# A change to a kernel

A Trainium2 kernel in raw Bass. Each change is traced through the code before it is run; then its result is given, and at the end why.

## The inputs

From the reference program:

~~~python
D_MODEL = 1024
BATCH = 1
SEQ = 512
DEPTH = 2
DEC_BATCH = 8
DEC_SEQ = 16
PAST_LEN = 128
CHUNK = 64
N_EVEN = (DEPTH + 1) // 2
N_ODD = DEPTH // 2
N_HEADS = 8
N_KV_HEADS = 2
Q_PER_KV = N_HEADS // N_KV_HEADS
HEAD_DIM = 64
ATTN_WIDTH = N_HEADS * HEAD_DIM
KV_WIDTH = N_KV_HEADS * HEAD_DIM
WINDOW = 128
WINDOW_CHUNKS = WINDOW // CHUNK
N_BUCKETS = 32
MAX_DISTANCE = 128
CONV_WIDTH = D_MODEL // 2
CONV_K = 3
IN_WIDTH = ATTN_WIDTH + 2 * KV_WIDTH + 3 * CONV_WIDTH
MIX_WIDTH = ATTN_WIDTH + CONV_WIDTH
SPLIT_POINTS = (ATTN_WIDTH, ATTN_WIDTH + KV_WIDTH, ATTN_WIDTH + 2 * KV_WIDTH,
                ATTN_WIDTH + 2 * KV_WIDTH + CONV_WIDTH, ATTN_WIDTH + 2 * KV_WIDTH + 2 * CONV_WIDTH)
POOL_SIZES = (2, 4, 8, 16)
POOL_GROUPS = len(POOL_SIZES)
POOL_GROUP = D_MODEL // POOL_GROUPS
POOL_MAX = max(POOL_SIZES)
D_FF = 2816
EPS = 1e-6
NEG = -1e30
kernel_name = "hybrid_streaming_encoder_step"
_drawn_inputs = setup_inputs
def setup_inputs(seed: int = 0) -> dict:
    key = jax.random.key(seed)
    ks = jax.random.split(key, 20)
    f32 = jnp.float32
    def nrm(k, shape, s):
        return s * jax.random.normal(k, shape, f32)
    lc = min(WINDOW, PAST_LEN)
    return {
        "x_prompt": nrm(ks[0], (BATCH, SEQ, D_MODEL), 1.0),
        "x_sample": nrm(ks[1], (DEC_BATCH, DEC_SEQ, D_MODEL), 1.0),
        "cache_attn_k": nrm(ks[2], (N_EVEN, DEC_BATCH, lc, N_KV_HEADS, HEAD_DIM), 1.0),
        "cache_attn_v": nrm(ks[3], (N_EVEN, DEC_BATCH, lc, N_KV_HEADS, HEAD_DIM), 1.0),
        "cache_conv": nrm(ks[4], (N_EVEN, DEC_BATCH, CONV_K - 1, CONV_WIDTH), 1.0),
        "cache_pool": nrm(ks[5], (N_ODD, DEC_BATCH, POOL_MAX - 1, D_MODEL), 1.0),
        "norm_g": 1.0 + nrm(ks[6], (DEPTH, 3, D_MODEL), 0.05),
        "ffn_w_gate": nrm(ks[7], (DEPTH, 2, D_MODEL, D_FF), D_MODEL ** -0.5),
        "ffn_w_up": nrm(ks[8], (DEPTH, 2, D_MODEL, D_FF), D_MODEL ** -0.5),
        "ffn_w_down": nrm(ks[9], (DEPTH, 2, D_FF, D_MODEL), D_FF ** -0.5),
        "mix_w_in": nrm(ks[10], (N_EVEN, D_MODEL, IN_WIDTH), D_MODEL ** -0.5),
        "mix_w_out": nrm(ks[11], (N_EVEN, MIX_WIDTH, D_MODEL), MIX_WIDTH ** -0.5),
        "conv_w": nrm(ks[12], (N_EVEN, CONV_K, CONV_WIDTH), CONV_K ** -0.5),
        "attn_sinks": nrm(ks[13], (N_EVEN, N_HEADS), 0.5),
        "rel_bias_table": nrm(ks[14], (N_BUCKETS, N_HEADS), 0.5),
        "pool_w": nrm(ks[15], (N_ODD, POOL_GROUPS, POOL_GROUP, POOL_GROUP), POOL_GROUP ** -0.5),
        "pool_scale": 1.0 + nrm(ks[16], (N_ODD, D_MODEL), 0.1),
        "final_norm_g": 1.0 + nrm(ks[17], (D_MODEL,), 0.05),
    }
def setup_inputs(seed=0):
    import zlib
    import numpy as np
    out = dict(_drawn_inputs(seed))
    spreads = {}
    factors = {'attn_sinks': 35.656, 'rel_bias_table': 2.917}
    for name, (base, spread) in spreads.items():
        noise = np.random.default_rng([zlib.crc32(name.encode()), seed]).standard_normal(out[name].shape)
        drawn = base * np.exp(spread * noise) if base else spread * noise
        out[name] = __import__('jax').numpy.asarray(drawn.astype(out[name].dtype))
    for name, factor in factors.items():
        out[name] = (out[name] * factor).astype(out[name].dtype)
    return out
~~~

## The kernel

This version passes the check below. Parts that the changes do not touch are left out, as marked.

~~~python
from contextlib import ExitStack
import numpy as np
import concourse.bass as bass
from concourse import mybir
F32 = mybir.dt.float32
F32R = mybir.dt.float32r
ACT = mybir.ActivationFunctionType
ALU = mybir.AluOpType
AX = mybir.AxisListType
P = 128
D_MODEL, D_FF = 1024, 2816
SEQ, STREAMS, T_NEW = 512, 8, 16
TOKENS = SEQ + STREAMS * T_NEW
HALF = TOKENS // 2
KT = D_MODEL // P
# ... lines 16 to 34 left out
IN_CHUNK = {"ffn0": 0, "mix": 22, "ffn1": 31, "ffn2": 53, "pool": 75, "ffn3": 76}
SPLIT_CHUNK = {"ffn0": 0, "mix": 4, "ffn1": 13, "ffn2": 17, "pool": 21, "ffn3": 22}
IN_UNIT = {"ffn0": 0, "mix": 8, "ffn1": 26, "ffn2": 34, "ffn3": 42}
OUT_UNIT = {"ffn0": 0, "mix": 64, "ffn1": 80, "ffn2": 144, "pool": 208, "ffn3": 224}
OUT_CHUNK = {"ffn0": 0, "mix": 32, "ffn1": 40, "ffn2": 72, "ffn3": 104}
OUT_LANDED = {"ffn0": (0, 16), "mix": (256, 48), "ffn1": (448, 16), "ffn2": (704, 16), "ffn3": (960, 16)}
FFN_INDEX = {"ffn0": 0, "ffn1": 1, "ffn2": 2, "ffn3": 3}
NORM = {"ffn0": 0, "mix": 1, "ffn1": 2, "ffn2": 3, "pool": 4, "ffn3": 5, "end": 6}
SPLIT_NORM = {0: 0, 1: 1, 2: 2, 3: 3, 5: 4}
ROWS_NORM = {4: 0, 6: 1}
FFN_PHASE = ("ffn0", "ffn1", "ffn2", "ffn3")
AFTER = {"ffn0": "mix", "mix": "ffn1", "ffn1": "ffn2", "ffn2": "pool", "pool": "ffn3", "ffn3": "end"}
# ... lines 47 to 53 left out
ROW_TURNS = [(0, 0, P), (1, 0, P), (2, 0, P // 2), (2, P // 2, P), (3, 0, P), (4, 0, P)]
ATTN_FROM = 3
def first_half_count(m):
    return 8 if m in (0, 5) else 14
def landed(n):
    return 32 * (n // 2 + 1) + (32 if n >= IN_CHUNK["mix"] + 1 else 0)
def out_order(g, i):
    return ((0, 0), (1, 0), (0, 1), (1, 1)) if i == 0 or (g, i) == (3, 3) else ((0, 0), (0, 1), (1, 0), (1, 1))
def first_k(phase):
    return 8 if phase == "mix" else GROUPS[0]
def wait(eng, sem, value):
    if not isinstance(value, int) or value > 0:
        eng.wait_ge(sem, value)
# ... lines 67 to 79 left out
def pooling_bands():
    out = np.zeros((P, 2 * len(POOL_SIZES), BAND), np.float32)
    r, c = np.arange(P)[:, None], np.arange(P)[None, :]
    for i, w in enumerate(POOL_SIZES):
        near = (c - r >= 0) & (c - r < w)
        own, first = near / w - (r == c), near / np.minimum(c + 1, w) - (r == c)
        for at, matrix in ((0, own), (P + 16, first)):
            out[:, 2 * i, at:at + P] = matrix
            out[:, 2 * i, at + P:at + P + HIST] = (P + c[:, :HIST] - r < w) / w
# ... lines 89 to 91 left out
def build(nc, ins, outs):
# ... lines 93 to 98 left out
    with ExitStack() as stack:
        keep = stack.enter_context
        def sbuf(name, shape, dt=F32):
            return keep(nc.sbuf_tensor(name, shape, dt))
        def over(name, shape, at, dt=F32):
            return nc.alloc_sbuf_tensor_at(name, shape, dt, offset=at)
        base = -(-nc.sbuf_base // 32) * 32
        x = sbuf("x", [P, KT, TOKENS])
        xg_hi = sbuf("xg_hi", [P, KT, TOKENS], F32R)
        xg_lo = sbuf("xg_lo", [P, KT, TOKENS], F32R)
        in_hi = sbuf("in_hi", [P, 2, 2, 8, P], F32R)
        in_lo = sbuf("in_lo", [P, 2, 2, 8, P], F32R)
        in_raw = sbuf("in_raw", [P, 2, 2, 8, P])
        XG_HI, XG_LO, W_HI, W_LO = (base + 20480 + i for i in (0, 20480, 40960, 57344))
        ss = sbuf("ss", [P, 2, HALF])
# ... lines 114 to 119 stand in the diff
        sink_s = sbuf("sink_s", [P, 1])
        row_rstd = sbuf("row_rstd", [P, 8])
        stats = sbuf("stats", [P, 3, 4])
        arena = -(-nc.sbuf_base // 32) * 32
        A_HI, A_LO = arena + 24832, arena + 24832 + 20480
        OUT_HI = arena + 68352 + 2560
# ... lines 126 to 174 left out
        x_nat = over("x_nat", [P, 5, D_MODEL], arena)
        squares = over("squares", [P, 2, D_MODEL], A_HI + 768)
        sq_sums = over("sq_sums", [P, 2, 5], A_LO + 2080)
        factors = over("factors", [P, 5, P], A_LO + 2144)
        norm_nat = over("norm_nat", [V_REST, P], A_LO)
        rest_nat = over("rest_nat", [V_ROWS - V_REST, P], A_LO + 1568)
        y_nat = over("y_nat", [P, 5, D_MODEL], arena)
# ... lines 182 to 184 left out
        h_rows = over("h_rows", [P, 5, D_MODEL], arena)
        h_hist = over("h_hist", [STREAMS * HIST, D_MODEL], arena + 20480)
        bands = over("bands", [P, KT, TOKENS], XG_HI)
        xg = over("xg", [P, KT, TOKENS], XG_LO)
        psum = keep(nc.psum_tensor("psum", [P, 8, 512], F32))
        def sem(name):
            return keep(nc.semaphore(name))
# ... lines 192 to 199 left out
        in_hi_done, in_split = sem("in_hi_done"), sem("in_split")
        out_hi_done, out_split = sem("out_hi_done"), sem("out_split")
        in_mm, in_read = sem("in_mm"), sem("in_read")
        gate_scaled, silu_done, hidden_done, hidden_hi, hidden_lo = (
            sem("gate_scaled"), sem("silu_done"), sem("hidden_done"), sem("hidden_hi"), sem("hidden_lo"))
# ... lines 205 to 210 stand in the diff
        vec_turned, vec_ready = sem("vec_turned"), sem("vec_ready")
        x_turned, x_ready = sem("x_turned"), sem("x_ready")
        line_mm, line_ready = sem("line_mm"), sem("line_ready")
        u_done, tap1_done, tail_kept = sem("u_done"), sem("tap1_done"), sem("tail_kept")
        kv_turned, kv_copied = sem("kv_turned"), sem("kv_copied")
# ... lines 216 to 232 left out
        def cols(half, lo=0, hi=HALF):
            return slice(half * HALF + lo, half * HALF + hi)
# ... lines 235 to 242 left out
        def row_stats(part):
            return [(slice(0, P), slice(0, 2)), (slice(0, 64), slice(2, 3))] if part == 0 else [(slice(0, P), slice(2, 5))]
        def sums_bank(r, part):
            return 0 if (r, part) == (0, 1) else 6
# ... lines 247 to 265 left out
        def weight_slots(tensor, lo, hi):
            return tensor[:].rearrange("p j t (h k) c -> p (j t h) (k c)", h=2)[:, lo:hi]
        def raw_blocks(slot, lo, hi):
            return in_raw[:, slot].rearrange("p t (h k) c -> p (t h) (k c)", h=2)[:, lo:hi]
# ... lines 270 to 288 left out
        for name, high, half, made in (("B11", 0, 0, b11_f), ("T1", 0, 1, b12_f), ("B21", 1, 0, b21_f), ("B22", 1, 1, b22_f)):
# ... lines 290 to 293 left out
        def _(sp):
# ... lines 295 to 306 left out
            def load_mix_in(c):
                n = IN_CHUNK["mix"] + c
# ... lines 309 to 311 left out
                if kind == "q":
                    for g in range(2):
                        for t in range(2):
                            at = g * 256 + (2 * j + t) * 64
                            sp.dma_start(in_raw[:, slot, t, :, g * 64:g * 64 + 64], wi[:, :, at:at + 64]).then_inc(in_landed[slot], 16)
                    return
                at = {"kv": (512, 640), "conv": (1280 + 128 * j, 1792 + 128 * j), "gate": (768 + 256 * j, 896 + 256 * j)}[kind]
                for t in range(2):
                    sp.dma_start(in_raw[:, slot, t], wi[:, :, at[t]:at[t] + P]).then_inc(in_landed[slot], 16)
            def load_mix_out(d):
                slot = d % 2
                wait(sp, out_split, OUT_CHUNK["mix"] + d - 1)
# ... lines 324 to 367 left out
            for tile, lo in ((2, 64), (3, 0), (4, 0)):
                load_x(tile, (lo, P), (0, D_MODEL), 3)
# ... lines 370 to 392 left out
            sp.wait_ge(kv_stored, 16 * 4)
            sp.wait_ge(rows_stored, 16 * 9)
        @block.tensor
        def _(pe):
            def product(dst, w_hi, w_lo, v_hi, v_lo, first, last):
                pe.matmul(dst, w_hi, v_hi, start=first, stop=False)
# ... lines 399 to 406 stand in the diff
                for tile, lo, hi in (((0, 0, P), (1, 0, P), (2, 0, 64)), ((2, 64, P), (3, 0, P), (4, 0, P)))[part]:
                    last = pe.matmul(psum[:, 6 + part, at:at + hi - lo], mean_w[lo:hi], factors[lo:hi, tile, lo:hi], start=True, stop=True)
                    at += hi - lo
                last.then_inc(mean_mm, 1)
            def row_sums(r, part):
                m = NORM[("pool", "end")[r]]
                wait(pe, ss_done, 16 * (m - 1) + (16 if part else 14))
                tokens = [(0, 0, P), (1, 0, P), (2, 0, P // 2)] if part == 0 else [(2, 0, P), (3, 0, P), (4, 0, P)]
                for tile, lo, hi in tokens:
                    last = pe.matmul(psum[lo:hi, sums_bank(r, part), tile:tile + 1],
                                     ss[:].rearrange("p a t -> p (a t)")[:, tile * P + lo:tile * P + hi],
                                     mean_w[:, 0:1], start=True, stop=True)
                last.then_inc(row_sums_mm, 1)
            def turn_rows(r, i):
                tile, _, hi = ROW_TURNS[i]
                wait(pe, xg_done, 16 * r + (14 if i < 3 else 15))
                if r == 0 and i == 3:
                    pe.wait_ge(row_rms_done, 2)
                before = i if r == 0 and i >= 3 else i - 1
                wait(pe, rows_left, 6 * r + before)
# ... lines 427 to 433 left out
            def turn_x(i):
# ... lines 435 to 437 left out
                at = 0
                for tile, lo, hi in (((0, 0, 128), (1, 0, 128), (2, 0, 64)), ((2, 64, 128), (3, 0, 128), (4, 0, 128)))[half]:
                    last = pe.transpose(psum[:, turn_bank(i), at:at + hi - lo], x_nat[lo:hi, tile, d * P:d * P + P], ident[lo:hi, lo:hi])
                    at += hi - lo
# ... lines 442 to 453 left out
            def between_first(q):
                def between(t, k):
                    if q == 1:
                        if (t, k) == (0, 1):
                            pe.wait_ge(start_landed[3], 16 * 3)
                        if (t, k) == (0, 0):
                            pe.wait_ge(vec_landed, 16 * 3)
                            pe.wait_ge(vec_ready, 1)
                            rest = V_ROWS - V_REST
                            pe.transpose(psum[:, 7, V_REST:V_ROWS], rest_nat[:, :], ident[0:rest, 0:rest]).then_inc(vec_turned, 1)
                            pe.wait_ge(const_landed, 32)
                            pe.matmul(psum[0:8, 6, 0:LINE], table[:, :], one_hot[:, :], start=True, stop=True).then_inc(line_mm, 1)
                        if k % 2 == 1:
                            turn_x(8 + 4 * t + k // 2)
                    if q == 2 and (t, k) == (0, 0):
                        pe.wait_ge(xg_lo_done, 2 * KT)
                        pe.wait_ge(x_ready, 2 * KT)
                    if q == 2 and (t, k) == (0, 1):
                        pe.wait_ge(line_ready, 1)
                        start_factor(0)
                    if q == 3 and (t, k) == (0, 4):
                        pe.wait_ge(vec_ready, 2)
                        start_factor(1)
                return between
# ... lines 478 to 490 left out
            def xg_ready(m, half):
                wait(pe, xg_lo_done, 16 * SPLIT_NORM[m] + (16 if half else first_half_count(m)))
# ... lines 493 to 500 left out
            def part(bank, slot, b):
                hi, lo, _ = block_parts[b]
                w_hi, w_lo = (weight_slots(w, slot, slot + 1)[:, 0].rearrange("p (k c) -> p k c", k=4) for w in (in_hi, in_lo))
                for k in range(4):
                    end = product(psum[:, bank, 0:HALF], w_hi[:, k], w_lo[:, k], hi[:, k], lo[:, k], k == 0, k == 3)
                end.then_inc(prod_mm, 1)
            def fast_in(s, fresh, used):
                for p, (b, bank) in enumerate(zip(PRODUCTS, PRODUCT_BANK)):
                    if p in (0, 2, 4, 6):
                        pe.wait_ge(fast_split, 4 * s + p // 2 + 1)
                    if fresh is not None:
                        pe.wait_ge(block_lo, 7 * fresh + BLOCKS.index(b) + 1)
                    if p == 0:
                        wait(pe, p1_done, s)
                    elif s > 0:
                        pe.wait_ge(evac_done, 7 * (s - 1) + (1, 2, 3, 5, 6, 7)[p - 1])
# ... lines 517 to 522 stand in the diff
                for pair in range(PLAIN // 2):
                    for q, (j, half) in enumerate(((0, 0), (1, 0), (0, 1), (1, 1))):
# ... lines 525 to 538 stand in the diff
                        fast_in(fast_chunk(index, f), index if f == PLAIN else None, OUT_UNIT[phase] + 16 * g)
                    hidden = 44 * index + 2 * (f0 + gk)
                    rows = ROWS_NORM.get(NORM[after]) if g == 3 else None
                    for i in range(4):
                        for q, (j, half) in enumerate(out_order(g, i)):
                            turning = rows is not None and (i, q) == (3, 3)
# ... lines 545 to 553 left out
                                if g and i == 0 and (j, half) == (1, 0) and k == 0:
                                    pe.wait_ge(evac_done, 7 * fast_chunk(index, f0 + gk - 1) + 7)
                                if turning and k == gk - 2:
                                    turn_rows(rows, 2)
                            out_unit(OUT_CHUNK[phase] + 8 * g + 2 * i + j, j, gk, OUT_UNIT[phase] + 16 * g + 4 * i + q, half,
                                     (f_out_hi, f_out_lo), (f_hi, f_lo), before_k, out_banks(g, i))
            pe.wait_ge(mean_ready, 1)
            def keep_busy(n):
                for _ in range(n):
                    pe.matmul(psum[:, 1, 0:P], mean_w[:], mean_w[:], start=True, stop=True)
            keep_busy(WARM[0])
            pe.wait_ge(pool_ready, 1)
            pe.wait_ge(norm_landed, 16)
            pe.transpose(psum[:, 7, 0:V_REST], norm_nat[:, :], ident[0:V_REST, 0:V_REST]).then_inc(vec_turned, 1)
            pe.wait_ge(start_landed[0], 16 * 3)
            turn_x(0)
            turn_x(1)
            keep_busy(WARM[1])
            pe.wait_ge(start_landed[1], 16 * 3)
# ... lines 573 to 578 left out
            def scores(t):
                wait(pe, scores_biased, t)
                if t == 0:
                    pe.wait_ge(in_read, IN_UNIT["mix"] + 4)
                if t == 4:
                    pe.wait_ge(in_read, IN_UNIT["mix"] + 6)
# ... lines 585 to 603 left out
            def turn_probs(t):
# ... lines 605 to 607 left out
                if t < NCHUNK:
                    for c3 in range(min(t + 1, 3)):
                        for pair in range(2):
                            at = (c3 % 2 * 2 + pair) * P
                            last = pe.transpose(psum[:, 6 + c3 // 2, at:at + P], probs_both[:, pair, c3].rearrange("p v k -> p (v k)"), ident[:, :])
# ... lines 613 to 636 left out
            def attention_step(i):
                if 0 <= i - 1 < ATTN_UNITS:
                    turn_probs(i - 1)
                if 0 <= i < ATTN_UNITS:
                    scores(i)
            for step, (c, half) in enumerate(MIX_UNITS):
# ... lines 643 to 650 stand in the diff
                    pe.wait_ge(rstd_done, 4)
                    pe.wait_ge(v_cleared, 1)
                    for c8 in range(NCHUNK):
                        last = pe.transpose(psum[:, 6 + c8 // 4, (c8 % 4) * P:(c8 % 4 + 1) * P],
                                            v_t[:, c8 * CHUNK:c8 * CHUNK + P], ident[:, :])
                    last.then_inc(kv_turned, 1)
# ... lines 657 to 659 left out
                if step == 3:
# ... lines 661 to 669 left out
                if step == 4:
# ... lines 671 to 674 left out
                if step > ATTN_FROM:
                    if step == ATTN_FROM + 2:
                        pe.wait_ge(cache_copied, 3)
                    attention_step(step - ATTN_FROM - 1)
# ... lines 679 to 686 left out
            for p, (d, half) in enumerate(PAIRED):
# ... lines 688 to 690 left out
                out_unit(OUT_CHUNK["mix"] + d, d, 8, OUT_UNIT["mix"] + p, half, (out_hi, out_lo), (a_hi, a_lo))
            ffn("ffn1", 1)
            ffn("ffn2", 2)
            def band(i):
# ... lines 695 to 708 left out
                own, first = (bands[:, 2 * g, HALF + at:HALF + at + P + HIST] for at in (0, P + 16))
# ... lines 710 to 715 left out
                for q, (rows, matrix, at) in enumerate(parts):
                    last = pe.matmul(dst[:, at:at + matrix.shape[1]], rows, matrix, start=(q == 0), stop=(q == len(parts) - 1), skip_group_check=True)
# ... lines 718 to 739 left out
                    pool_product(i - 3)
            ffn("ffn3", 3)
            turn_rows(1, 3)
            row_sums(1, 1)
            turn_rows(1, 4)
# ... lines 745 to 750 stand in the diff
            def row_rms(r, part):
                act.wait_ge(row_sums_mm, 2 * r + part + 1)
                bank = sums_bank(r, part)
                for rows, c in row_stats(part):
                    last = act.activation(row_rstd[rows, c], psum[rows, bank, c], ACT.Sqrt, bias=eps[rows, 0:1])
                last.then_inc(row_rms_done, 1)
            def rows_out(r, i):
                tile, lo, hi = ROW_TURNS[i]
                act.wait_ge(rows_turned, 6 * r + i + 1)
                act.wait_ge(row_rstd_done, 2 * (r + 1) + (1 if i < 3 else 2))
                act.activation((h_rows, y_nat)[r][lo:hi, tile, 0:512], psum[lo:hi, 2 * rows_pair(r, i)], ACT.Copy,
                               scale=row_rstd[lo:hi, tile:tile + 1]).then_inc(rows_left, 1)
            def square(i, tile, lo, hi, b):
                columns = slice(0, D_MODEL) if b is None else slice(512 * b, 512 * b + 512)
                wait(act, squared, i - 1)
                act.activation(squares[lo:hi, i % 2, columns], x_nat[lo:hi, tile, columns], ACT.Square,
                               accum_out=sq_sums[lo:hi, b or 0, tile:tile + 1]).then_inc(squared, 1)
            def start_rms(part):
                if part == 0:
# ... lines 770 to 772 left out
                for rows, c in row_stats(part):
                    last = act.activation(row_rstd[rows, c], sq_sums[rows, 0, c], ACT.Sqrt, bias=eps[rows, 0:1], scale=1.0 / D_MODEL)
                last.then_inc(rms_done, 1)
            def first_hi(t, b):
                act.activation(in_hi[:, 0, t, 4 * b:4 * b + 4], in_raw[:, 0, t, 4 * b:4 * b + 4], ACT.Copy).then_inc(in_hi_done if b else first_hi_done, 1)
            def in_hi_tile(slot, t):
                act.activation(in_hi[:, slot, t], in_raw[:, slot, t], ACT.Copy).then_inc(in_hi_done, 1)
# ... lines 780 to 783 left out
            def out_hi_split(to, d, value, k, used):
                act.wait_ge(out_landed[d % 2], value)
                wait(act, out_mm, used)
                act.activation(to[:, d % 2, 0:k], out_raw[:, d % 2, 0:k], ACT.Copy).then_inc(out_hi_done, 1)
            def fast_hi_split(to, src):
                act.activation(weight_slots(in_hi, *to), src, ACT.Copy).then_inc(fast_hi, 1)
            def block_split(name):
                hi, _, made = block_parts[name]
                act.activation(hi[:], made[:], ACT.Copy).then_inc(block_hi, 1)
            def toward_norm(m, p, d, half, v):
                act.wait_ge(x_updated, v + 1)
                wait(act, ss_done, 16 * (m - 1) + p - 1)
                act.activation(sq(p % 2), x[:, d, cols(half)], ACT.Square).then_inc(sq_done, 1)
                if m in SPLIT_NORM:
                    act.activation(xg_hi[:, d, cols(half)], x[:, d, cols(half)], ACT.Copy,
                                   scale=vec[:, bass.ds(8 * m + d, 1)]).then_inc(xg_hi_done, 1)
            def start_high(i):
                half, d = i // 8, i % 8
                act.wait_ge(x_turned, i + 1)
                act.activation(xg_hi[:, d, cols(half)], psum[:, turn_bank(i), 0:HALF], ACT.Copy, scale=vec[:, d:d + 1]).then_inc(xg_hi_done, 1)
            def start_copy(i):
                half, d = i // 8, i % 8
                wait(act, xg_lo_done, i + 1)
                act.activation(x[:, d, cols(half)], psum[:, turn_bank(i), 0:HALF], ACT.Copy).then_inc(x_ready, 1)
            def start_tile(i):
                half, d = i // 8, i % 8
                act.wait_ge(x_turned, i + 1)
                act.activation(x[:, d, cols(half)], psum[:, turn_bank(i), 0:HALF], ACT.Copy).then_inc(x_ready, 1)
# ... lines 812 to 856 left out
            def hidden_split(i, half, done, b):
                act.wait_ge(hidden_done, done)
                act.activation(f_hi[:, i, cols(half)], f_t2[b], ACT.Copy).then_inc(hidden_hi, 1)
            def ffn(phase, index):
                after = AFTER[phase]
                for pair in range(PLAIN // 2):
                    for q in range(4):
                        u = 44 * index + 4 * pair + q
                        plain = 8 * index + 4 * pair + q
# ... lines 866 to 871 stand in the diff
                        act.activation(t1[:, q % 2], t1[:, q % 2], ACT.Silu).then_inc(silu_done, 1)
                        hidden_split(2 * pair + q % 2, q // 2, u + 1, q % 2)
                        if pair == 0 and index == 0 and q == 1:
                            out_hi_split(f_out_hi, 0, 16, GROUPS[0], 0)
                            out_hi_split(f_out_hi, 1, 16, GROUPS[0], 0)
                        if pair == 0 and q >= 2 and index:
# ... lines 878 to 884 left out
                for g, gk in enumerate(GROUPS):
                    f0 = sum(GROUPS[:g])
                    for f in range(f0, f0 + gk) if g else ():
# ... lines 888 to 894 left out
                        act.activation(p1[:, :], psum[:, 0, 0:HALF], ACT.Copy).then_inc(p1_done, 1)
# ... lines 896 to 905 left out
                    rows = ROWS_NORM.get(NORM[after]) if g == 3 else None
                    for i in range(4):
                        v = OUT_UNIT[phase] + 16 * g + 4 * i
                        for q in range(4):
# ... lines 910 to 915 left out
                            if half:
                                if i == 3 and g == 3:
                                    if after not in ("mix", "end"):
# ... lines 919 to 923 left out
                            if g == 3:
                                toward_norm(NORM[after], 4 * i + q, 2 * i + j, half, v + q)
# ... lines 926 to 948 left out
            act.activation(vec[:, 0:V_REST], psum[:, 7, 0:V_REST], ACT.Copy).then_inc(vec_ready, 1)
# ... lines 950 to 978 left out
            act.activation(vec[:, V_REST:], psum[:, 7, V_REST:V_ROWS], ACT.Copy).then_inc(vec_ready, 1)
            act.wait_ge(line_mm, 1)
            act.activation(line[:, :], psum[0:8, 6, 0:LINE], ACT.Copy).then_inc(line_ready, 1)
# ... lines 982 to 987 left out
            for i, (tile, lo) in enumerate(((2, 64), (3, 0), (4, 0))):
                square(6 + i, tile, lo, P, None)
# ... lines 990 to 1006 left out
            def copy_probs(t):
                act.wait_ge(probs_turned, t + 1)
                if t < NCHUNK:
                    first = min(t + 1, 2)
                    last = act.activation(probs_t0[:, 0:first].rearrange("p c a q -> p (c a q)"), psum[:, 6, 0:256 * first], ACT.Copy)
                    rest = 0 if t < 2 else P
                else:
                    act.activation(probs_t0[:, 0].rearrange("p a q -> p (a q)"), psum[:, 6, 0:2 * P], ACT.Copy)
                    rest = T_NEW
                if rest:
                    last = act.activation(probs_t1[0:rest].rearrange("p a q -> p (a q)"), psum[0:rest, 7, 0:2 * P], ACT.Copy)
                last.then_inc(probs_copied, 1)
            def attn_out(t):
                act.wait_ge(values_mm, t + 1)
                for dst, src in attn_views(t, a_hi):
                    last = act.activation(dst, src, ACT.Copy)
# ... lines 1023 to 1031 left out
            def split_weights(step):
                if step >= 0 and MIX_UNITS[step][1]:
                    act.wait_ge(in_mm, IN_UNIT["mix"] + step + 1)
                    in_hi_split(IN_CHUNK["mix"] + MIX_UNITS[step][0] + 2)
            branch = 0
            conv = 0
            for step, (c, half) in enumerate(MIX_UNITS):
# ... lines 1039 to 1044 stand in the diff
                    act.wait_ge(u_done, conv + 1)
                    for dst, src in conv_views(j, half, 0):
                        last = act.activation(dst, src, ACT.Copy, scale=vec[:, V_CONV + j:V_CONV + j + 1])
                    last.then_inc(tap0_done, 1)
                    conv += 1
                if kind == "gate":
                    if branch == 0:
                        act.wait_ge(kv_stored, 16 * 4)
                    for t in range(2):
                        act.wait_ge(branch_done, branch + 1)
                        act.activation(a_hi[:, 4 + 2 * j + t, cols(half)], t2[:, t], ACT.Copy).then_inc(branch_hi, 1)
                        branch += 1
                if step == 2:
# ... lines 1058 to 1060 left out
                    act.activation(v_both[64:128, 0:4, 64:128], first[64:128, :, 64:128], ACT.Copy)
                    act.activation(v_both[0:64, 0:3, 0:64], first[0:64, 1:4, 0:64], ACT.Copy).then_inc(kv_copied, 1)
                    act.activation(v_both[64:128, 4:8, 64:128], second[64:128, :, 64:128], ACT.Copy)
                    act.activation(v_both[0:64, 3:7, 0:64], second[0:64, :, 0:64], ACT.Copy)
                    act.activation(kv_rows[:, 3], second[:, 3], ACT.Copy).then_inc(kv_copied, 1)
                    act.wait_ge(kv_turned, 2)
                    act.activation(v_both[0:64, 7, 0:64], psum[0:64, 4, 384 + 0:384 + 64], ACT.Copy)
                    act.activation(kv_rows[:, 0:3], psum[:, 4, 0:384].rearrange("p (a b) -> p a b", a=3), ACT.Copy).then_inc(kv_copied, 1)
                if step == 3:
                    act.wait_ge(vs_turned, 1)
                    act.activation(vs_nat[:, :], psum[0:T_NEW, 6:8].rearrange("p a (b c) -> p (a b) c", b=4), ACT.Copy).then_inc(cache_copied, 1)
                    act.wait_ge(cconv_turned, 1)
                    act.activation(conv_hist[:, :, :], psum[:, 4, 0:64].rearrange("p (a b) -> p a b", a=4), ACT.Copy).then_inc(cache_copied, 1)
                if step == 4:
                    act.wait_ge(ck_turned, 1)
                    act.activation(ck_t[:, :], psum[:, 6:8].rearrange("p a (b c) -> p (a b) c", b=4), ACT.Copy).then_inc(cache_copied, 1)
                if step > ATTN_FROM:
                    attention_step(step - ATTN_FROM - 1)
                if step == len(MIX_UNITS) - 2:
                    act.wait_ge(scores_mm, ATTN_UNITS)
                    act.wait_ge(scores_biased, ATTN_UNITS)
                    for d in range(2):
                        out_hi_split(out_hi, d, OUT_LANDED["mix"][0] + 48, 8, OUT_UNIT["mix"])
# ... lines 1084 to 1088 left out
            act.activation(conv_rows[:, :], psum[0:18, 7, :], ACT.Copy).then_inc(tail_copied, 1)
            for p, (d, half) in enumerate(PAIRED):
                if half:
                    if d < 6:
                        out_hi_split(out_hi, d, OUT_LANDED["mix"][0] + 48 * ((d + 2) // 2 + 1), 8, OUT_UNIT["mix"] + p + 1)
                    else:
                        out_hi_split(f_out_hi, d, OUT_LANDED["ffn1"][0] + 16, GROUPS[0], OUT_UNIT["mix"] + p + 1)
                toward_norm(NORM["ffn1"], p, d, half, OUT_UNIT["mix"] + p)
            ffn("ffn1", 1)
            ffn("ffn2", 2)
            for i in range(2 * KT + 4):
                if i in (4, 5, 6):
                    rows_out(0, i - 1)
                if i < 2 * KT:
                    act.wait_ge(band_mm, i + 1)
                    act.activation(a_hi[:, i % KT, cols(i // KT)], psum[:, 4 + (i + 2) % 4, 0:HALF], ACT.Copy).then_inc(band_hi, 1)
                if i == 3:
                    row_rms(0, 1)
                if i >= 4:
                    toward_norm(NORM["ffn3"], i - 4, (i - 4) % KT, (i - 4) // KT, OUT_UNIT["pool"] + i - 4)
# ... lines 1109 to 1115 left out
        def _(dve):
            def in_lo_tile(slot, c, t):
                dve.wait_ge(in_hi_done, 2 * c + t + 1)
                dve.tensor_tensor(in_lo[:, slot, t], in_raw[:, slot, t], in_hi[:, slot, t].bitcast(F32), ALU.subtract).then_inc(in_split, 1)
# ... lines 1120 to 1122 left out
            def out_lo_split(to_hi, to_lo, slot, c, k):
                wait(dve, out_hi_done, c + 1)
                dve.tensor_tensor(to_lo[:, slot, 0:k], out_raw[:, slot, 0:k], to_hi[:, slot, 0:k].bitcast(F32), ALU.subtract).then_inc(out_split, 1)
            def fast_lo_split(value, to, src):
                dve.wait_ge(fast_hi, value)
                dve.tensor_tensor(weight_slots(in_lo, *to), src, weight_slots(in_hi, *to).bitcast(F32), ALU.subtract).then_inc(fast_split, 1)
            def block_split(index, name):
                hi, lo, made = block_parts[name]
                dve.wait_ge(block_hi, 7 * index + BLOCKS.index(name) + 1)
                dve.tensor_tensor(lo[:], made[:], hi[:].bitcast(F32), ALU.subtract).then_inc(block_lo, 1)
# ... lines 1133 to 1137 left out
            def toward_norm(m, p, d, half, v=None):
# ... lines 1139 to 1142 left out
                wait(dve, ss_done, 16 * (m - 1) + p)
                dve.wait_ge(ss_cleared, 2 * m)
                dve.tensor_tensor(ss[:, half], ss[:, half], sq(p % 2), ALU.add).then_inc(ss_done, 1)
                if m in SPLIT_NORM:
                    sm = SPLIT_NORM[m]
                    wait(dve, xg_hi_done, 16 * sm + p + 1)
                    dve.scalar_tensor_tensor(xg_lo[:, d, cols(half)], x[:, d, cols(half)], vec[:, bass.ds(8 * m + d, 1)],
                                             xg_hi[:, d, cols(half)].bitcast(F32), ALU.mult, ALU.subtract).then_inc(xg_lo_done, 1)
            def start_low(i):
                half, d = i // 8, i % 8
                dve.wait_ge(xg_hi_done, i + 1)
                dve.scalar_tensor_tensor(xg_lo[:, d, cols(half)], psum[:, turn_bank(i), 0:HALF], vec[:, d:d + 1],
                                         xg_hi[:, d, cols(half)].bitcast(F32), ALU.mult, ALU.subtract).then_inc(xg_lo_done, 1)
            def first_low(t, b):
                dve.wait_ge(in_hi_done if b else first_hi_done, t + 1)
                dve.tensor_tensor(in_lo[:, 0, t, 4 * b:4 * b + 4], in_raw[:, 0, t, 4 * b:4 * b + 4],
                                  in_hi[:, 0, t, 4 * b:4 * b + 4].bitcast(F32), ALU.subtract).then_inc(in_split if b else first_split, 1)
# ... lines 1160 to 1164 left out
            def start_factors(part):
                dve.wait_ge(rms_done, part + 1)
                for rows, c in row_stats(part):
                    last = dve.reciprocal(row_rstd[rows, c], row_rstd[rows, c])
                last.then_inc(row_rstd_done, 1)
                dve.wait_ge(row_rstd_done, part + 1)
                for tile, lo, hi in (((0, 0, P), (1, 0, P), (2, 0, 64)), ((2, 64, P), (3, 0, P), (4, 0, P)))[part]:
                    last = dve.tensor_scalar(factors[lo:hi, tile], ident[lo:hi], row_rstd[lo:hi, tile:tile + 1], float(D_MODEL), ALU.mult, ALU.mult)
                last.then_inc(factors_done, 1)
            def start_factor(part):
                dve.wait_ge(mean_mm, part + 1)
                dve.tensor_copy(rstd[:, part], psum[:, 6 + part, 0:HALF]).then_inc(rstd_done, 1)
                dve.wait_ge(rstd_done, part + 1)
            def update_x(v, d, half, bank, scale):
# ... lines 1179 to 1184 stand in the diff
                dve.memset(ss[:, half], 0.0).then_inc(ss_cleared, 1)
                dve.wait_ge(rstd_done, 2 * SPLIT_NORM[m] + half + 1)
            def row_factor(r, part):
                dve.wait_ge(row_rms_done, 2 * r + part + 1)
                for rows, c in row_stats(part):
                    last = dve.reciprocal(row_rstd[rows, c], row_rstd[rows, c])
                last.then_inc(row_rstd_done, 1)
                dve.wait_ge(row_rstd_done, 2 * (r + 1) + part + 1)
            def rows_out(r, i):
                tile, lo, hi = ROW_TURNS[i]
                dve.wait_ge(rows_turned, 6 * r + i + 1)
                dve.tensor_scalar((h_rows, y_nat)[r][lo:hi, tile, 512:1024], psum[lo:hi, 2 * rows_pair(r, i) + 1],
                                  row_rstd[lo:hi, tile:tile + 1], None, ALU.mult).then_inc(rows_right, 1)
# ... lines 1198 to 1226 left out
                dve.tensor_tensor(t2a[:, :], t2a[:, :], t1[:, 1], ALU.mult).then_inc(hidden_done, 1)
            def hidden_split(i, half, done, b):
                dve.wait_ge(hidden_hi, done)
                dve.tensor_tensor(f_lo[:, i, cols(half)], f_t2[b], f_hi[:, i, cols(half)].bitcast(F32), ALU.subtract).then_inc(hidden_lo, 1)
            def ffn(phase, index):
# ... lines 1232 to 1237 stand in the diff
                    for q in range(4):
                        half, b = q // 2, q % 2
                        u = 44 * index + 4 * pair + q
                        plain = 8 * index + 4 * pair + q
                        unit = IN_UNIT[phase] + 4 * pair + q
# ... lines 1243 to 1300 left out
                for g, gk in enumerate(GROUPS):
# ... lines 1302 to 1323 left out
                    rows = ROWS_NORM.get(NORM[after]) if g == 3 else None
                    for i in range(4):
                        v = OUT_UNIT[phase] + 16 * g + 4 * i
                        for q, (b, half) in enumerate(out_order(g, i)):
# ... lines 1328 to 1333 left out
                            if half:
                                if i == 3 and g == 3:
                                    if after not in ("mix", "end"):
# ... lines 1337 to 1340 left out
                            if g == 3:
                                toward_norm(NORM[after], 4 * i + q, 2 * i + b, half, v + q)
                            if g == 0:
                                blocks_between(i, q)
                            elif g < 3 and (i, q) == (1, 3):
                                for split in weights_early(f0 + gk):
                                    fast_lo_split(*split)
                            elif g < 3 and (i, q) == (2, 3):
                                weights_late(f0 + gk)
# ... lines 1350 to 1356 stand in the diff
            dve.memset(stats[:], 0.0).then_inc(dve_ready, 1)
            dve.wait_ge(pool_ready, 1)
            dve.wait_ge(vec_ready, 1)
            start_low(0)
            start_low(1)
            first_low(0, 0)
# ... lines 1363 to 1417 left out
            def attn_out(t):
                dve.wait_ge(attn_hi, t + 1)
                for (dst, src), (hi, _) in zip(attn_views(t, a_lo), attn_views(t, a_hi)):
                    last = dve.tensor_tensor(dst, src, hi.bitcast(F32), ALU.subtract)
                last.then_inc(attn_lo, 1)
            def attention_out(i):
                if 0 <= i - 2 < ATTN_UNITS:
                    attn_out(i - 2)
            def attention_step(i):
# ... lines 1427 to 1432 stand in the diff
                    in_lo_split((IN_CHUNK["mix"] + c) % 2, SPLIT_CHUNK["mix"] + c + 2)
            conv = tails = branch = 0
            for step, (c, half) in enumerate(MIX_UNITS):
                kind, j = MIX_CHUNKS[c]
                bank = 2 * (step % 2)
                unit = IN_UNIT["mix"] + step
                attention_out(step - ATTN_FROM - 1)
                split_weights(step - 1)
                if step in (0, 1):
                    norm_factor(NORM["mix"], half)
                dve.wait_ge(in_mm, unit + 1)
                if kind in ("kv", "q"):
                    for t in range(2):
# ... lines 1446 to 1454 left out
                        for dst, lo, hi, n_parts in parts:
                            src, r = psum[:, bank + t, lo:hi], rstd[:, half, lo:hi]
# ... lines 1457 to 1491 left out
                if kind == "gate":
# ... lines 1493 to 1501 left out
                    for t in range(2):
                        dve.wait_ge(branch_hi, branch + t + 1)
                        dve.tensor_tensor(a_lo[:, 4 + 2 * j + t, cols(half)], t2[:, t],
                                          a_hi[:, 4 + 2 * j + t, cols(half)].bitcast(F32), ALU.subtract).then_inc(branch_lo, 1)
                    branch += 2
                if step == ATTN_FROM + 1:
                    dve.wait_ge(bias_landed, 16 * 32)
                if step > ATTN_FROM:
                    attention_step(step - ATTN_FROM - 1)
                if step == len(MIX_UNITS) - 2:
                    for d in range(2):
                        out_lo_split(out_hi, out_lo, d, OUT_CHUNK["mix"] + d, 8)
# ... lines 1514 to 1517 left out
            for p, (d, half) in enumerate(PAIRED):
                update_x(OUT_UNIT["mix"] + p, d, half, 4 + d % 2, 1.0)
                if half:
                    if d < 6:
                        out_lo_split(out_hi, out_lo, d % 2, OUT_CHUNK["mix"] + d + 2, 8)
                    else:
                        out_lo_split(f_out_hi, f_out_lo, d % 2, OUT_CHUNK["mix"] + d + 2, GROUPS[0])
                toward_norm(NORM["ffn1"], p, d, half)
            ffn("ffn1", 1)
            ffn("ffn2", 2)
            for i in range(2 * KT + 5):
# ... lines 1529 to 1533 left out
                if i < 2 * KT:
                    c = cols(i // KT)
                    dve.wait_ge(band_hi, i + 1)
                    dve.tensor_tensor(a_lo[:, i % KT, c], psum[:, 4 + (i + 2) % 4, 0:HALF], a_hi[:, i % KT, c].bitcast(F32),
                                      ALU.subtract).then_inc(band_lo, 1)
                if i == 3:
                    row_factor(0, 1)
                    dve.memset(ss[:], 0.0).then_inc(ss_cleared, 2)
                if i >= 5:
                    toward_norm(NORM["ffn3"], i - 5, (i - 5) % KT, (i - 5) // KT)
# ... lines 1544 to 1549 left out
        def _(pool):
            def less(index, made, a, b, newest):
                pool.wait_ge(block_made, 8 * index + MADE[newest])
                for k in range(4):
                    last = pool.tensor_tensor(made[:, k], a[:, k], b[:, k], ALU.subtract)
                last.then_inc(block_made, 1)
            def weight_sum(to, a, b, op):
                for part in (slice(0, 2 * P), slice(2 * P, 4 * P)):
                    last = pool.tensor_tensor(to[:, part], a[:, part], b[:, part], op)
                last.then_inc(sum_done, 1)
            def block_and_weight_sums(phase, index):
# ... lines 1561 to 1564 left out
                for f in range(PLAIN, FT):
# ... lines 1566 to 1573 left out
                    weight_sum(sums[:, 1], raw[:, 0], raw[:, 2], ALU.subtract)
# ... lines 1575 to 1577 left out
                    weight_sum(sums[:, 0], raw[:, 2], raw[:, 0], ALU.subtract)
                    pool.wait_ge(sum_done, 4 * s + 3)
                    wait(pool, fast_split, 4 * s)
                    weight_sum(sums[:, 2], raw[:, 1], sums[:, 0], ALU.subtract)
            pool.memset(ident[:], 0.0).then_inc(ident_cleared, 1)
            pool.wait_ge(ident_cleared, 1)
            pool.affine_select(out=ident[:], in_=ident[:], compare_op=ALU.not_equal, fill=1.0, base=0,
# ... lines 1585 to 1597 left out
            pool.wait_ge(out_mm, OUT_UNIT["mix"])
# ... lines 1599 to 1633 left out
OUTPUTS = [(1, SEQ, D_MODEL), (STREAMS, T_NEW, D_MODEL), (1, 1, WINDOW, 2, HD), (1, 1, WINDOW, 2, HD), (1, 1, 2, 512),
           (1, 1, HIST, D_MODEL), (1, STREAMS, T_NEW, 2, HD), (1, STREAMS, T_NEW, 2, HD), (1, STREAMS, 2, 512),
           (1, STREAMS, HIST, D_MODEL)]
# ... lines 1637 to 1650 left out
~~~

## The check

Each version is built for the chip and then run in the instruction-level simulator with its race detector on. The run must end, and the outputs must be finite and agree with the reference within bounds. A version can fail by a data race, a semaphore race, a deadlock, NaN or inf, wrong values, a read of memory that it has not written, or a refusal by the build. The simulator fills memory that was never written with NaN and refuses most reads of bytes that still belong to an earlier tile.

## Change 1, to the kernel above

~~~diff
--- before.py
+++ after.py
@@ -114,6 +114,10 @@
         rstd = sbuf("rstd", [P, 2, HALF])
         mean_w = sbuf("mean_w", [P, P])
         ident = sbuf("ident", [P, P])
+        SS = base + 3 * 20480 + 3 * 16384
+        ss_hi = over("ss_hi", [P, 2, HALF], SS + 2560, F32R)
+        ss_lo = over("ss_lo", [P, 2, HALF], SS, F32R)
+        mean_r = over("mean_r", [P, P], SS + 5120, F32R)
         eps = sbuf("eps", [P, 8])
         vec = sbuf("vec", [P, V_ROWS])
         sink_p = sbuf("sink_p", [P, 2, 2, 1])
@@ -205,6 +209,7 @@
         out_mm, x_updated = sem("out_mm"), sem("x_updated")
         sq_done, ss_done, xg_hi_done, xg_lo_done = sem("sq_done"), sem("ss_done"), sem("xg_hi_done"), sem("xg_lo_done")
         rms_done = sem("rms_done")
+        ss_hi_done, ss_lo_done = sem("ss_hi_done"), sem("ss_lo_done")
         squared, totalled, factors_done = sem("squared"), sem("totalled"), sem("factors_done")
         mean_mm, rstd_done, ss_cleared = sem("mean_mm"), sem("rstd_done"), sem("ss_cleared")
         pool_ready, dve_ready, mean_ready = sem("pool_ready"), sem("dve_ready"), sem("mean_ready")
@@ -399,8 +404,9 @@
                 pe.matmul(dst, w_hi, v_lo, start=False, stop=False)
                 return pe.matmul(dst, w_lo, v_hi, start=False, stop=last)
             def norm_mean(m, half):
-                wait(pe, ss_done, 16 * (m - 1) + (16 if half else first_half_count(m)))
-                pe.matmul(psum[:, 6 + half, 0:HALF], mean_w[:], ss[:, half], start=True, stop=True).then_inc(mean_mm, 1)
+                pe.wait_ge(ss_lo_done, 2 * SPLIT_NORM[m] - 1 + half)
+                pe.matmul(psum[:, 6 + half, 0:HALF], mean_r[:], ss_hi[:, half], start=True, stop=False)
+                pe.matmul(psum[:, 6 + half, 0:HALF], mean_r[:], ss_lo[:, half], start=False, stop=True).then_inc(mean_mm, 1)
             def start_factor(part):
                 pe.wait_ge(factors_done, part + 1)
                 at = 0
@@ -517,6 +523,8 @@
                     if p >= 4:
                         wait(pe, x_updated, used)
                     part(bank, p, b)
+            def first_mean(m):
+                return lambda t, k: norm_mean(m, 0) if (t, k) == (1, 4) else None
             def ffn(phase, index):
                 m = NORM[phase]
                 after = AFTER[phase]
@@ -525,14 +533,15 @@
                         f = 2 * pair + j
                         if pair == 0 and j == 0 and index:
                             xg_ready(m, half)
-                            norm_mean(m, half)
+                            if half:
+                                norm_mean(m, half)
                         if pair == 0 and index == 3 and q == 1:
                             pe.wait_ge(x_updated, OUT_UNIT["ffn3"])
                         if (index, pair, q) == (0, 0, 0):
                             first_unit()
                             continue
                         in_unit(SPLIT_CHUNK[phase] + f, (IN_CHUNK[phase] + f) % 2, in_bank(phase, 4 * pair + q), IN_UNIT[phase] + 4 * pair + q, half,
-                                between_first(4 * pair + q) if index == 0 else None, 1 if index else 2)
+                                between_first(4 * pair + q) if index == 0 else first_mean(m) if pair == q == 0 else None, 1 if index else 2)
                 for g, gk in enumerate(GROUPS):
                     f0 = sum(GROUPS[:g])
                     for f in range(f0, f0 + gk) if g else ():
@@ -643,8 +652,10 @@
                 n = IN_CHUNK["mix"] + c
                 if step in (0, 1):
                     xg_ready(NORM["mix"], half)
-                    norm_mean(NORM["mix"], half)
+                    if half:
+                        norm_mean(NORM["mix"], half)
                 in_unit(SPLIT_CHUNK["mix"] + c, n % 2, 2 * (step % 2), IN_UNIT["mix"] + step, half,
+                        first_mean(NORM["mix"]) if step == 0 else
                         lambda t, k: attention_values(step - ATTN_FROM - 1) if (t, k) == (1, 0) else None)
                 if step == 2:
                     pe.wait_ge(in_read, IN_UNIT["mix"] + 2)
@@ -745,6 +756,10 @@
             turn_rows(1, 5)
         @block.scalar
         def _(act):
+            def ss_high(m):
+                for half in range(2):
+                    act.wait_ge(ss_done, 16 * (m - 1) + (16 if half else first_half_count(m)))
+                    act.activation(ss_hi[:, half], ss[:, half], ACT.Copy).then_inc(ss_hi_done, 1)
             def rms(m, half):
                 act.wait_ge(mean_mm, 2 * SPLIT_NORM[m] + half + 1)
                 act.activation(rstd[:, half], psum[:, 6 + half, 0:HALF], ACT.Sqrt, bias=eps[:, 0:1]).then_inc(rms_done, 1)
@@ -866,6 +881,8 @@
                         if index == 0 and pair == 0 and q in (1, 2):
                             act.wait_ge(in_mm, q + 2)
                             in_hi_split(q + 1)
+                        if pair == 0 and q == 0 and index:
+                            ss_high(NORM[phase])
                         if pair == 0 and q in (0, 2) and index:
                             rms(NORM[phase], q // 2)
                         act.wait_ge(gate_scaled, plain + 1)
@@ -1039,6 +1056,8 @@
                 kind, j = MIX_CHUNKS[c]
                 attention_out(step - ATTN_FROM - 1)
                 split_weights(step - 1)
+                if step == 0:
+                    ss_high(NORM["mix"])
                 if step in (0, 1):
                     rms(NORM["mix"], half)
                 if kind == "conv":
@@ -1179,6 +1198,10 @@
                 wait(dve, out_mm, v + 1)
                 dve.scalar_tensor_tensor(x[:, d, cols(half)], psum[:, bank, 0:HALF], scale, x[:, d, cols(half)],
                                          ALU.mult, ALU.add).then_inc(x_updated, 1)
+            def ss_low(m):
+                for half in range(2):
+                    dve.wait_ge(ss_hi_done, 2 * SPLIT_NORM[m] - 1 + half)
+                    dve.tensor_tensor(ss_lo[:, half], ss[:, half], ss_hi[:, half].bitcast(F32), ALU.subtract).then_inc(ss_lo_done, 1)
             def norm_factor(m, half):
                 dve.wait_ge(rms_done, 2 * SPLIT_NORM[m] + half + 1)
                 dve.reciprocal(rstd[:, half], rstd[:, half]).then_inc(rstd_done, 1)
@@ -1232,6 +1255,7 @@
                 m, after = NORM[phase], AFTER[phase]
                 if index > 0:
                     dve.wait_ge(ss_done, 16 * m)
+                    ss_low(m)
                 else:
                     dve.wait_ge(vec_ready, 2)
                 for pair in range(PLAIN // 2):
@@ -1350,7 +1374,7 @@
                             if g == 3 and after != "end" and (i, q) in NEXT_TILES:
                                 slot, t = NEXT_TILES[i, q]
                                 in_lo_tile((IN_CHUNK[after] + slot) % 2, SPLIT_CHUNK[after] + slot, t)
-            dve.memset(mean_w[:], 1.0 / D_MODEL).then_inc(mean_ready, 1)
+            dve.memset(mean_r[:].bitcast(F32), 1.0 / D_MODEL).then_inc(mean_ready, 1)
             dve.memset(eps[:], EPS)
             dve.memset(ss[:, 0], 0.0).then_inc(ss_cleared, 1)
             dve.memset(ss[:, 1], 0.0).then_inc(ss_cleared, 1)
@@ -1427,6 +1451,7 @@
                 if 0 <= i < ATTN_UNITS:
                     bias_scores(i)
             dve.wait_ge(ss_done, 16 * NORM["mix"])
+            ss_low(NORM["mix"])
             def split_weights(step):
                 if step >= 0 and MIX_UNITS[step][1]:
                     c = MIX_UNITS[step][0]
~~~

### Trace

1. Hunks in diff order.
- SBUF: `SS`, then `ss_hi` at SS+2560, `ss_lo` at SS, `mean_r` at SS+5120, all F32R views.
- Two semaphores, `ss_hi_done` and `ss_lo_done`.
- PE `norm_mean`: waits on `ss_lo_done`, then two F32R matmuls into bank 6 + half.
- PE `first_mean(m)`: a callback issuing `norm_mean(m, 0)` at (t, k) == (1, 4).
- PE `ffn` and the mix loop: the half-0 mean moves inside the first unit; the half-1 mean stays in front of its unit.
- ACT `ss_high(m)`: two copies `ss` → `ss_hi`, called before `rms` in ffn (index > 0) and in mix step 0.
- DVE `ss_low(m)`: two subtracts into `ss_lo`, called after the wait `ss_done >= 16*m` in ffn and in mix.
- DVE initial memset: `mean_w[:]` becomes `mean_r[:].bitcast(F32)`.

2. Addresses. KT = 8, TOKENS = 640, HALF = 320. `x`, `xg_hi` and `xg_lo` take 8·640·4 = 20480 bytes each. `in_hi`, `in_lo` and `in_raw` take 2·2·8·128·4 = 16384 each. So SS = base + 61440 + 49152 is where `ss` begins. This agrees with `W_HI` at base + 20480 + 40960 = base + 61440. `ss` is 2560 bytes, `rstd` 2560, `mean_w` 512. Hence `ss_lo` lies exactly on `ss`, `ss_hi` exactly on `rstd`, and `mean_r` exactly on `mean_w`. No new space is needed.

3. Is `mean_w` left unwritten? It is still read by `keep_busy`, `start_factor` and `row_sums`. The memset through `mean_r[:].bitcast(F32)` covers all 512 bytes per partition of the same addresses, and `pe.wait_ge(mean_ready, 1)` precedes the PE work. The value 1/1024 is a power of two, so no reduced mantissa can change it. Closed by the address sum.

4. Counts. `ss_high` runs for m = 1, 2, 3, 5, which are SPLIT_NORM 1, 2, 3, 4, with two increments each. For m = 1 the waits are 2·1−1+0 = 1 and 2. For m = 2 they are 3 and 4. For m = 5 they are 7 and 8, the final totals. `ss_lo_done` follows the same sequence. `mean_mm` is incremented only on the second matmul, still once per mean, so `rms` waiting for 2·sm + half + 1 is unchanged. One engine increments each new semaphore. No shortfall appears.

5. Does the in-place `ss_lo` destroy data still needed? For each half, ACT reads `ss`, then raises `ss_hi_done`; DVE waits for that, then writes `ss_lo` over `ss`. Source and destination are the same element at the same address, with no shifted overlap, and `tensor_tensor` has no mode that splits one tensor over two ports. DVE's own earlier adds to `ss` are covered by `dve.wait_ge(ss_done, 16 * m)`, the semaphore the Trainium skill's VectorE page asks for between a write and a read on one engine. Afterwards `dve.memset(ss[:, half], 0.0)` stands behind the `rms_done` wait. That chain is PE matmul → `mean_mm` → ACT `rms` → `rms_done`, so PE has finished with `ss_lo[:, half]`. Ordered.

6. Does ACT copy half 0 too soon? The wait is 16(m−1) + 14 for m = 1, 2, 3. With `out_order` at (3, 3) being (0,0), (1,0), (0,1), (1,1), units 12 and 13 are half 0 and 14 and 15 are half 1, so 14 adds finish half 0 in the ffn. For m = 5 the pool loop uses half = (i−5)//KT, so 8 adds finish it. For m = 2 the order in `PAIRED` is left out, but the removed `norm_mean` waited for exactly this value before reading the same half, so the meaning of the count is fixed.

7. Does writing `ss_hi` trample a live `rstd`? The old factor must be dead. Formerly `rms` wrote `rstd[:, 0]` after a mean that waited for 14 (or 8) adds, and `rstd[:, 1]` after 16. The new writes carry the same two waits directly on ACT. The add that raises `ss_done` stands on DVE after the earlier scaling by `rstd` in that phase's units. In the new phase, DVE reads `rstd[:, 0]` only after `norm_factor(m, 0)`, and half 1 only after its own factor. `rms` writing `rstd[:, half]` over `ss_hi[:, half]` waits on `mean_mm`. PE had waited on `ss_lo_done`, so DVE's read of `ss_hi` is over too; PE's first matmul precedes the incrementing one, and matmuls complete in program order by the TensorE page. Closed.

8. Could the moved half-0 mean deadlock? Take ffn1. PE starts unit 0 on `xg_lo_done`, and at (1, 4) waits `ss_lo_done >= 3`. DVE reaches `ss_low(2)` once `ss_done >= 32`, whose sources are output units already issued by PE. ACT reaches `ss_high(2)` at pair 0, q 0, and the printed lines ahead of it in that iteration apply to index 0 only. ACT then waits in `rms` for `mean_mm`, and DVE in `norm_factor`. PE now needs both weight tiles of chunk 0 before it can reach (1, 4), while ACT and DVE are parked. Were those split earlier? `NEXT_TILES` splits the next phase's tiles during the g == 3 output units, and in mix the in-loop split is of `MIX_UNITS[step][0] + 2`, so chunks 0 and 1 come beforehand. The pool-to-ffn3 splits are in omitted lines; nothing printed puts chunk 0's split after `ss_high`.

9. The mix. DVE calls `ss_low` before its step loop, ACT at step 0 after helpers that do nothing at step 0. PE passes `first_mean` for step 0 only, where the displaced lambda would call `attention_values(-4)`. At step 1, `norm_mean` for half 1 waits for 2, already reached or independent of PE's next work. The cycle does not form.

10. PSUM. Mix unit 0 uses banks 0 and 1, and the mean uses bank 6, so its `start=True` clears no bits of the open groups. The ffn's `in_bank` is left out. Bank 6 was read by ACT after an immediate mean while unit 0 ran, so unit 0 in bank 6 could not have passed. The mean still precedes unit 1. Its new condition is later than the old one, since DVE requires all 16 adds, so earlier `update_x` reads of bank 6 are no less finished.

11. Operands and accuracy. Both matmul operands are F32R with 128×128 stationary and 320 columns, as in `product`; 320 fp32 fit one bank. `ss_hi` is rounded by an ACT Copy and `ss_lo` holds the remainder in an F32R output, so the sum keeps nearly all of fp32. The one operand filled through an F32 view is `mean_r`; the Trainium skill does not say whether a build requires an F32R operand to be produced under that type. This stays a residual risk.

12. Row norms (m = 4, 6) still read `ss` and `mean_w` as F32; `ss_low` never runs for those m, so the raw sums stay intact. The `ss_cleared` counts are unchanged.

13. Weighing. No ordering, count or value fault was found. The riskiest access is `ss_hi` over `rstd`, closed by the two `ss_done` waits in `ss_high` and the `mean_mm` wait in `rms`. What remains is the F32 memset behind an F32R operand, a possible build refusal, and the unseen split of ffn3's first chunk. The forecast is that the version passes.

Verdict before the run: it passes the check (chance of passing: 77 in 100).

### Result

The version read memory that it had not written, or went out of bounds.

~~~text
RuntimeError: Attempt to read data for sbuf tensor mean_w (id: 14) accessed memory that's potentially conflicting with
  - mean_r_51 (line 104, 
~~~

## Trying a fix

The message, cut after "line 104,", says that a read of `mean_w` (id 14) meets bytes now held by `mean_r_51`. The change lays `mean_r` at SS+5120, exactly `mean_w`'s 512 bytes, and its memset fills them through `mean_r[:].bitcast(F32)`. `keep_busy`, `start_factor` and `row_sums` still read `mean_w`; on printed lines `keep_busy` comes first, right after `mean_ready`. Step 3 proved that the bytes are filled, but the check also asks which tensor wrote them last. The repair must make every F32 reader name the writer. Rebinding `mean_w` to an F32 view of `mean_r` does so for all readers and takes no space. `ss` and `rstd` need no such mend: memset and `rms` rewrite them under their own names before their next reads.

~~~diff
--- before.py
+++ after.py
@@ -119,4 +119,5 @@
         ss_lo = over("ss_lo", [P, 2, HALF], SS, F32R)
         mean_r = over("mean_r", [P, P], SS + 5120, F32R)
+        mean_w = mean_r[:].bitcast(F32)
         eps = sbuf("eps", [P, 8])
         vec = sbuf("vec", [P, V_ROWS])
~~~

All uses of `mean_w` now slice a view of `mean_r`, the tensor that the memset writes, so the refused read should be gone with address, value, counts and space unchanged. The first `sbuf` line still reserves the 512 bytes. What remains is whatever the early stop hid: the in-place `ss_lo` over `ss`, `ss_hi` over `rstd`, the moved mean at (1, 4), and the F32 fill behind an F32R operand. These look sound on the printed lines, so passing is likelier than not. Chance of passing: 76 in 100.

The patched version passed the check.

The run confirms that one name for writer and readers ends the refusal, and that nothing further in the change failed the check. Addresses, instructions, waits and space are those of the failing version, so the patch quiets the check while the program does the same as before; it was not run on a chip. No overlap and no part of the change is given up. The try's claim that `ss` and `rstd` need no mend was traced on printed lines alone; the passing run met no refused read of either.

## Why change 1 failed

The check's statement says that most reads of bytes that still belong to an earlier tile are refused. The change makes the memset write `mean_r`, while `keep_busy`, `start_factor` and `row_sums` still read `mean_w`; the message reports such a read, although the bytes are written and the read is ordered. Before the change `dve.memset(mean_w[:], 1.0 / D_MODEL)` and the reads used one tensor, so writer and reader agreed.

On a chip the bytes are the same 512 per partition, hold 1/1024 and are ordered by `mean_ready`, so by the code's addresses this read would return the right values: only the checker objects (not run on a chip).

The trace in hindsight. Step 3 went wrong. It asked "Is `mean_w` left unwritten?" and ended "Closed by the address sum". The sum is correct, but equal addresses were taken to settle ownership, without a check of the names under which the bytes were written and read.

Steps 2, 5 and 7 recount correctly on bytes and order but pass over the same question for `ss_lo` on `ss` and `ss_hi` on `rstd`. Step 12 says rightly that the row norms still read `mean_w`, and does not ask which tensor holds its bytes either. The overlays on `ss` and `rstd` remain in the patched version; there the printed code writes each name again before reading it, with the `ss` memset behind `norm_factor`'s reciprocal and with `rms` writing `rstd`.

Steps 11 and 13 named a possible build refusal of the F32 memset behind an F32R operand. The patched version keeps that memset and passes, so it was no fault under this check. Step 13 named the wrong access as the riskiest.

To carry over. When a change lays a second tensor over an existing one and writes the bytes under the new name, check every later read of the old name that no new write under the old name precedes: equal addresses do not satisfy a checker that tracks which tensor holds the bytes, whereas a bitcast of one tensor does.
